# A change to a kernel

A Trainium2 kernel in Tile. Each change is traced through the code before it is run; then its result is given, and at the end why.

## The inputs

From the reference program:

~~~python
D_MODEL = 1024
BATCH = 1
SEQ = 256
DEPTH = 2
HEAD_DIM = 64
N_HEAD_SLOTS = D_MODEL // HEAD_DIM
MIX_WIDTH = N_HEAD_SLOTS * HEAD_DIM
HEADS_PER_MIXER = N_HEAD_SLOTS // 2
KV_HEADS = 2
GROUP = HEADS_PER_MIXER // KV_HEADS
HQ = HEADS_PER_MIXER * HEAD_DIM
KVW = KV_HEADS * HEAD_DIM
Q_BLOCK = 128
NSA_CMP_LEN = 32
NSA_CMP_STRIDE = 16
NSA_SEL_LEN = 64
NSA_SEL_TOP = 8
NSA_WINDOW = 512
NSA_FORCE = 1e4
SWA_WINDOW = 128
MOBA_BLOCK = 256
MOBA_TOP = 3
MOBA_Q_CHUNK = 32
REL_BUCKETS = 32
REL_MAX_DIST = 128
D_FF = ((8 * D_MODEL // 3 + 255) // 256) * 256
RMS_EPS = 1e-6
NEG = -1e30
AB_WIDTH = HQ + 6 * KVW + 3 * HEADS_PER_MIXER + HQ + 2 * KVW
CD_WIDTH = HQ + 2 * KVW + 3 * HQ
N_EVEN = (DEPTH + 1) // 2
N_ODD = DEPTH // 2
ATTN_HEADS = 8
ATTN_WIDTH = ATTN_HEADS * HEAD_DIM
GLA_HEADS = 4
GLA_DK = 64
GLA_DV = 128
GLA_K_WIDTH = GLA_HEADS * GLA_DK
GLA_V_WIDTH = GLA_HEADS * GLA_DV
GLA_GATE_RANK = 16
GLA_TAU = 16.0
GLA_CHUNK = 64
ROPE_THETA = 500000.0
def setup_inputs(seed=0):
    out = dict(first_inputs(seed))
    for name, value in second_inputs(seed + 1).items():
        if name != "x":
            out[name + "_2"] = value
    return out
def setup_inputs(seed=0):
    import zlib
    import numpy as np
    out = dict(_drawn_inputs(seed))
    spreads = {}
    factors = {'swa_sinks': 3.789}
    for name, (base, spread) in spreads.items():
        noise = np.random.default_rng([zlib.crc32(name.encode()), seed]).standard_normal(out[name].shape)
        drawn = base * np.exp(spread * noise) if base else spread * noise
        out[name] = __import__('jax').numpy.asarray(drawn.astype(out[name].dtype))
    for name, factor in factors.items():
        out[name] = (out[name] * factor).astype(out[name].dtype)
    return out
~~~

## The kernel

This version passes the check below. Parts that the changes do not touch are left out, as marked.

~~~python
import math
from contextlib import ExitStack
import numpy as np
import concourse.bass as bass
from concourse import mybir
import concourse._compat as _compat
def _warn_once_fixed(msg, *args, **kwargs):
    pass
_compat.warn_once_per_call_stack = _warn_once_fixed
_compat.log.warn_once_per_call_stack = _warn_once_fixed
F32 = mybir.dt.float32
F32R = mybir.dt.float32r
# ... lines 13 to 19 left out
P = 128
D = 1024
# ... lines 22 to 26 left out
INV8 = 0.125
# ... lines 28 to 53 left out
def _add(name, a):
    a = np.asarray(a, np.float32)
    full = np.zeros((P, a.shape[1]), np.float32)
# ... lines 57 to 115 left out
def _gateup(wg, wu):
    a = wg.reshape(2, 4, P, NU, 256)
# ... lines 118 to 120 left out
def _narrow(w):
# ... lines 122 to 127 stand in the diff
        pool = lambda name, bufs, **k: ctx.enter_context(tc.tile_pool(name=name, bufs=bufs, **k))
        self.cst = pool("cst", 1)
        self.raw = pool("raw", 2)
        self.whi = pool("whi", 4)
        self.wlo = pool("wlo", 4)
        self.h4 = pool("h4", 2)
        self.bs = pool("bs", 3)
        self.sm = pool("sm", 2)
        self.psY = [pool(f"psY{t}", 2, space=PSUM) for t in range(2)]
        self.psG = pool("psG", 2, space=PSUM)
        self.psT = pool("psT", 2, space=PSUM)
        self.dram = pool("dram", 1, space=DRAM)
        self.units = {}
        self.silu = None
    def pool(self, name):
        return self.tc.tile_pool(name=name, bufs=1, reuse_waits="tile")
    def w(self, name, shape, dt=F32, bufs=1):
        return self.ph.tile(list(shape), dt, name=name, tag=name, bufs=bufs)
# ... lines 146 to 148 left out
        return self.bs.tile(list(shape), F32, name=name, tag="junk")
    def small(self, name, shape, bufs=2):
        return self.sm.tile(list(shape), F32, name=name, tag=name, bufs=bufs)
    def tps(self, shape, name="pt"):
        return self.psT.tile(list(shape), F32, name=name, tag="pt")
# ... lines 154 to 165 left out
    def unit(self, src, shape, phase=False):
        nc = self.nc
        n = int(np.prod(shape))
        if phase:
            raw, hi, lo = self.w("draw", [P, 2048], F32, 2), *self.pair("d", [P, 2048], 2)
        else:
            raw = self.raw.tile([P, 2048], F32, name="raw", tag="raw")
            hi = self.whi.tile([P, 2048], F32R, name="whi", tag="whi")
            lo = self.wlo.tile([P, 2048], F32R, name="wlo", tag="wlo")
        nc.sync.dma_start(raw[:, :n], src)
        nc.scalar.activation(hi[:, :n], raw[:, :n], AF.Copy)
        nc.vector.tensor_sub(lo[:, :n], raw[:, :n], hi[:, :n].bitcast(F32))
        r = lambda x: x[:, :n].rearrange("p (k c) -> p k c", k=shape[0])
        return r(hi), r(lo)
# ... lines 180 to 185 left out
        return [(hi, lo)]
# ... lines 187 to 193 stand in the diff
        return self.units[key]
    def mm3(self, out, hT, k, wu, kk, start, stop, cs=None):
        hi, lo = hT[:2]
        wh, wl = wu
        wh, wl = (wh[:, kk], wl[:, kk]) if cs is None else (wh[:, kk, cs], wl[:, kk, cs])
        mm = self.nc.tensor.matmul
        mm(out, hi[:, k], wh, start=start, stop=False)
        mm(out, hi[:, k], wl, start=False, stop=False)
        mm(out, lo[:, k], wh, start=False, stop=stop)
    def proj(self, hT, W, ncol=512):
# ... lines 204 to 211 stand in the diff
        self.nc.scalar.activation(out, ps, AF.Copy, scale=scale)
    def rstd(self, v, n, tag):
# ... lines 214 to 217 left out
        nc.vector.tensor_scalar(y, a, -1.0, float(0x5F1FFFF9), op0=OP.mult, op1=OP.add)
        y = tl[:, 1]
        e = 1 + 3.1e-7
        for it, (c1, c0) in enumerate(((-0.703952253, 0.703952253 * 2.38924456), (-0.5 * e, 1.5 * e))):
# ... lines 222 to 231 left out
    def split(self, ps, hi, lo, scale=1.0):
        nc = self.nc
        nc.scalar.activation(hi, ps, AF.Copy, scale=scale)
        if isinstance(scale, float) and scale == 1.0:
            nc.vector.tensor_sub(lo, ps, hi.bitcast(F32))
        else:
            nc.vector.scalar_tensor_tensor(lo, ps, scale, hi.bitcast(F32), op0=OP.mult, op1=OP.subtract)
    def split_bd(self, ps, hi, lo, scale):
        sc = self.cap(scale)
        for half in range(2):
# ... lines 242 to 244 left out
    def meansq(self, src, tag):
# ... lines 246 to 250 left out
        v = self.small(f"v{tag}", [P, 1])
        nc.vector.scalar_tensor_tensor(v, acc[:, 0:1], EPS, acc[:, 1:2], op0=OP.add, op1=OP.add)
        return v
    def transposes(self, blocks, name="pt"):
        pt = self.tps([P, len(blocks), P], name)
        for k, b in enumerate(blocks):
            self.nc.tensor.transpose(pt[:, k], b, self.ident)
        return pt
    def pre_norm(self, t, m):
        nc = self.nc
        x = self.x[t]
        halves = [x[:, :512], x[:, 512:]]
# ... lines 263 to 268 stand in the diff
                src = self.junk("xn")
# ... lines 270 to 272 left out
            if m < 4:
                ht = self.junk("ht", [P, 4, P])
                s = self.scol[m][:, g * 4:g * 4 + 4]
                for k in range(4):
                    nc.scalar.activation(hi[:, g * 4 + k], pt[:, k], AF.Identity, scale=a[:, k:k + 1],
                                         bias=s[:, k:k + 1])
                    nc.vector.tensor_scalar(ht[:, k], pt[:, k], a[:, k:k + 1], s[:, k:k + 1],
                                            op0=OP.mult, op1=OP.add)
                nc.vector.tensor_sub(lo[:, g * 4:g * 4 + 4], ht, hi[:, g * 4:g * 4 + 4].bitcast(F32))
            else:
                for k in range(4):
                    self.split(pt[:, k], hi[:, g * 4 + k], lo[:, g * 4 + k], a[:, k:k + 1])
        if m >= 4:
# ... lines 286 to 291 stand in the diff
        x = self.x[t]
        yg = []
        for c in range(2):
            u = self.junk("yg")
            nc.vector.tensor_mul(u, y[c], self.gw[m][:, c * 512:c * 512 + 512])
            yg.append(u)
        r = self.rstd(v, 1, f"y{t}")
        for c in range(2):
            cs = slice(c * 512, c * 512 + 512)
            nc.vector.scalar_tensor_tensor(x[:, cs], yg[c], r, x[:, cs], op0=OP.mult, op1=OP.add)
            if m == self.upto - 1:
                nc.sync.dma_start(self.out[t * P:(t + 1) * P, cs], x[:, cs])
    def mod_chunk(self, m, ch, pool=None):
# ... lines 305 to 319 left out
        pt = self.tps([P, 512], "pm")
        if ch < 4:
# ... lines 322 to 326 left out
            else:
                t = self.small("msc", [P, 4])
                nc.vector.scalar_tensor_tensor(t, pt[:, :4], 1.0, self.col(f"bsc{m}")[:, o:o + 4],
                                               op0=OP.add, op1=OP.add)
                nc.vector.tensor_mul(self.acol[m][:, o:o + 4], t, self.col(f"nw{m}")[:, o:o + 4])
        else:
            o = (ch - 4) * 512
            if ch == 4:
# ... lines 335 to 340 left out
            nc.vector.tensor_mul(gw, gw, b)
# ... lines 342 to 347 stand in the diff
        nc.scalar.dma_start(tab, self.i["rel"])
# ... lines 349 to 351 left out
        pt = self.tps([P, 512], "pe")
# ... lines 353 to 357 left out
        self.big = [p.tile([P, 8, 256], F32, name=f"big{b}") for b, p in enumerate(self.bigp)]
        for b in range(2):
# ... lines 360 to 362 left out
            for k in range(4):
# ... lines 364 to 370 stand in the diff
        for n, (a, b) in enumerate(((q[0], k[0]), (q[0], k[1]), (q[1], k[0]))):
            nc.tensor.matmul(s, a, b[:, :, :nk], start=(n == 0), stop=(n == 2))
        pr = self.w(f"pr{t}", [P, 2, nk], F32, 2)
        st = self.small(f"st{t}", [P, 3, 2], 4)
        for half in range(2):
            nc.vector.tensor_tensor_reduce(pr[:, half], s[:, half], bias_of(half), -1.0,
                                           1e30 if sink is None else sink[half],
# ... lines 378 to 414 stand in the diff
            if r is None:
                nc.vector.tensor_mul(g, sg, pg[:, 256:])
            else:
                nc.vector.scalar_tensor_tensor(g, pg[:, 256:], r, sg, op0=OP.mult, op1=OP.mult)
            pt = self.transposes([g[:, k * P:(k + 1) * P] for k in range(2)], "pgt")
            gT = self.pair("g", [P, 2, P], 2)
            self.split(pt, *gT)
# ... lines 422 to 428 stand in the diff
            for t in range(2):
                for u, wu, wd in W:
                    tile(u, t, wu, wd)
# ... lines 432 to 442 stand in the diff
        nsink = self.w("nsink", [P, 8])
        nc.vector.tensor_scalar_mul(nsink, sink, -1.0)
        wg = self.small_unit(self.i["abg"], 24)
# ... lines 446 to 452 stand in the diff
        heads = lambda z, j: z.rearrange("p (a j) d -> p a j d", a=2)[:, :, j]
        stats = lambda z, j: z.rearrange("p (a j) -> p a j", a=2)[:, :, j]
        big = self.big
        def keys(n, pt, t):
# ... lines 457 to 479 stand in the diff
                    pt = ptk[:, 2 * i:2 * i + 2]
                    nc.vector.tensor_copy(k2[i][0:64, :, t * P:(t + 1) * P], pt[0:64])
                    if t == 0:
                        nc.vector.tensor_copy(k2[i][64:128, :, 0:P - 1], pt[64:128, :, 1:])
# ... lines 484 to 510 stand in the diff
                if b == 0:
                    nc.vector.tensor_mul(heads(oa[t], j), o, f)
                else:
                    for half in range(2):
# ... lines 515 to 557 stand in the diff
        ct = []
        for i in range(2):
            cw = self.w("cmpw", [P, 16, 64])
            nc.scalar.dma_start(cw, self.i["wk" if i == 0 else "wv"])
            kp = self.junk("kp", [P, 16, 2, 15])
            for g in range(2):
                for w in (0, 8):
                    src = k2[i][:, g, 2 * w:2 * w + 240].rearrange("p (n i) -> p i n", i=16)
# ... lines 566 to 570 left out
                                 stop=(l == 15))
# ... lines 572 to 577 stand in the diff
        half = self.cap("half")
        for g in range(2):
            self.split(pt[:, g * 15:g * 15 + 15], kc[0][:, g, :15], kc[1][:, g, :15], half[:, g:g + 1])
        for z in kc:
# ... lines 582 to 588 stand in the diff
    def nsa_cmp(self, t, q, gate, oa):
        nc = self.nc
        nb = 15 if t else 7
        kc, vbd = self.cmp
        s = self.yps(t, [P, 2, 4, 16], "psc")
        for j in range(4):
            for n, (a, b) in enumerate(((0, 0), (0, 1), (1, 0))):
# ... lines 596 to 598 left out
        nc.vector.tensor_add(z, s.rearrange("p a j n -> p (a j) n")[:, :, :nb],
                             self.big[0][:, :, (31 if t else 159)::16])
        mx = self.small("mxc", [P, 8])
        nc.vector.tensor_reduce(mx, z, axis=AX.X, op=OP.max)
        nc.vector.tensor_sub(z, z, mx.unsqueeze(2).broadcast_to([P, 8, nb]))
        pc = self.pcmp
        nc.scalar.activation(pc[:, :, :nb], z, AF.Exp)
        f = self.small("fc", [P, 8])
        nc.vector.tensor_reduce(f, pc[:, :, :nb], axis=AX.X, op=OP.add)
        nc.vector.reciprocal(f, f)
# ... lines 609 to 623 stand in the diff
        vd = [self.w(f"vd{t}", [P, 4, P]) for t in range(2)]
        oa = [self.w(f"oa{t}", [P, 8, 64]) for t in range(2)]
        ob = [self.w(f"ob{t}", [P, 8, 64]) for t in range(2)]
        flat = lambda z: z.rearrange("p h d -> p (h d)")
# ... lines 628 to 673 stand in the diff
        z = self.yps(t, [P, n, 2, P], "pz")
        for kt in range(n):
            for m, (a, b) in enumerate(((0, 0), (0, 1), (1, 0))):
                nc.tensor.matmul(z[:, kt], kd[kt][a], q[b], start=(kt + m == 0), stop=(m == 2), skip_group_check=True)
        sp = self.w(f"sp{t}", [P, n, 2, P])
        nc.scalar.activation(sp, z, AF.Abs)
        nc.scalar.activation(sp, sp, AF.Exp, scale=-1.0)
        nc.scalar.activation(sp, sp, AF.Ln, bias=1.0)
        nc.vector.scalar_tensor_tensor(sp, z, 0.0, sp, op0=OP.max, op1=OP.add)
        strict = lambda x: nc.gpsimd.affine_select(out=x, in_=x, pattern=[[0, 2], [1, P]], compare_op=OP.is_gt,
                                                   fill=0.0, base=0, channel_multiplier=-1)
# ... lines 685 to 690 stand in the diff
            for x in (hi, lo):
                nc.tensor.matmul(z[:, 0], self.nr[:, 1], x[:, 1], start=False, stop=(x is lo), skip_group_check=True)
# ... lines 693 to 705 stand in the diff
        gb = self.col(f"glab{l}")
# ... lines 707 to 710 left out
        gain = {}
        for n, tag in (("an", "macc"), ("gn", "gb")):
            gain[n] = self.bs.tile([P, 512], F32, name=n, tag=tag, bufs=1)
            nc.scalar.dma_start(gain[n], self.row_bcast(f"{n}{l}"))
        wl = self.small_unit(self.i["hylow"][l], 16)
        av = [self.w(f"av{t}", [P, 4, P]) for t in range(2)]
        gv = [self.w(f"gv{t}", [P, 4, P]) for t in range(2)]
        sg = [self.w(f"sgr{t}", [P, 512]) for t in range(2)]
        oa = [self.w(f"oa{t}", [P, 8, 64]) for t in range(2)]
        ob = [self.w(f"ob{t}", [P, 4, P]) for t in range(2)]
# ... lines 721 to 742 stand in the diff
            q[t, j] = self.pair(f"q{t}", [P, P], 2)
            ts = slice(t * P, t * P + P)
# ... lines 745 to 778 stand in the diff
        rp = self.cap("rope")[:, t * 32:t * 32 + 32]
        b = lambda c, n: c.unsqueeze(1).broadcast_to([P, 4, n])
        m = [self.small(f"rp{i}", [P, 4, 16]) for i in range(2)]
# ... lines 782 to 785 left out
    def gla_prep(self, t, st, hT, wl, wgu, gb):
# ... lines 787 to 789 left out
        pt = self.transposes([st[:, j * P:(j + 1) * P] for j in range(4)])
        for half in range(2):
            nc.scalar.activation(q[:, :, half], pt[:, :2], AF.Copy, scale=self.cap("half8")[:, half:half + 1])
        nc.vector.tensor_copy(k, pt[:, 2:])
        pr = self.junk("gpr", [P, 4, 64])
        nc.vector.scalar_tensor_tensor(pr.rearrange("p h d -> p (h d)"), st[:, :256], INV8, st[:, 256:],
# ... lines 796 to 802 stand in the diff
        nc.tensor.transpose(pt, gl, self.ident)
# ... lines 804 to 813 left out
        nc.scalar.activation(a, a, AF.Exp, scale=-1.0)
# ... lines 815 to 830 left out
    def gla_levels(self, t, gla):
        nc = self.nc
        g = gla[t]
# ... lines 834 to 837 left out
        for lv in range(1, 8):
            w, hf = 1 << lv, 1 << (lv - 1)
            n = P // w
            blk = lambda z: z.rearrange("p c (n w) -> p c n w", w=w)
# ... lines 842 to 854 stand in the diff
            pp = self.tps([P, 4, 64], "pgp")
            for p in range(2):
                nc.tensor.matmul(pp[:, 2 * p:2 * p + 2], X[:, p], Y[:, p], start=True, stop=True)
            if lv == 7:
                nc.vector.tensor_copy(at[0:64, :, 64:], pp[0:64])
# ... lines 860 to 865 stand in the diff
                nc.tensor.matmul(pp[:, 2 * p:2 * p + 2], gla[0]["x"][:, p], g["x"][:, p], start=True, stop=True)
            g["ax"] = self.w("gax", [P, 4, P])
            nc.scalar.activation(g["ax"], pp, AF.Copy)
    def gla_out(self, t, gla, gv, sg, ob):
        nc = self.nc
        o = self.yps(t, [P, 4, P], "pgo")
        for h in range(4):
            if t:
                nc.tensor.matmul(o[:, h], gla[1]["ax"][:, h], gv[0][:, h], start=(h == 0), stop=False,
                                 skip_group_check=True)
            nc.tensor.matmul(o[:, h], gla[t]["at"][:, h], gv[t][:, h], start=(t == 0 and h == 0), stop=True,
                             skip_group_check=True)
        ss = self.small("ss4", [P, 4])
        for h in range(4):
            junk = self.junk("sqj")
            nc.scalar.activation(junk[:, :P], o[:, h], AF.Square, accum_out=ss[:, h:h + 1])
        nc.vector.tensor_scalar(ss, ss, 1.0 / 128.0, EPS, op0=OP.mult, op1=OP.add)
        r = self.rstd(ss, 4, f"g{t}")
        nc.vector.tensor_mul(ob, o, r.unsqueeze(2).broadcast_to([P, 4, P]))
        ob = ob.rearrange("p h d -> p (h d)")
        nc.vector.tensor_mul(ob, ob, sg)
# ... lines 887 to 895 stand in the diff
        self.cols = self.cst.tile([P, NCOL], F32, name="cols")
        nc.sync.dma_start(self.cols, self.i["cols"])
        self.x = []
        for t in range(2):
            x = self.cst.tile([P, D], F32, name=f"x{t}")
            nc.scalar.dma_start(x, self.i["x"][t * P:(t + 1) * P, :])
            self.x.append(x)
# ... lines 903 to 910 left out
        big = [ExitStack(), ExitStack()]
        self.bigp = [b.enter_context(self.pool(f"big{k}")) for k, b in enumerate(big)]
        with self.pool("boot") as boot, self.tc.tile_pool(name="bootraw", bufs=4, reuse_waits="tile") as br:
# ... lines 914 to 924 stand in the diff
            if m in (0, 2):
                big[1 - m // 2].close()
        for b in big:
            b.close()
# ... lines 929 to 961 stand in the diff
def _layout(g):
    a = {n: np.asarray(v) for n, v in g.items()}
# ... lines 964 to 995 left out
    cmp = lambda v: v.reshape(16, 2, 64, 64).transpose(1, 2, 0, 3).reshape(P, 16, 64)
    r["wk"], r["wv"] = cmp(a["nsa_cmp_wk"][0]), cmp(a["nsa_cmp_wv"][0])
    w = a["w_in_cd"][0]
    parts = [v.reshape(D, 4, P) for v in (pairs(w[:, :512]), w[:, 768:1280], w[:, 1280:1792], w[:, 1792:])]
# ... lines 1000 to 1003 left out
    for v in w:
        parts = [z.reshape(D, 4, P) for z in (v[:, :512], v[:, 512:1024], v[:, 1024:1536], v[:, 2048:2560])]
# ... lines 1006 to 1017 left out
def kernel(**inputs):
# ... lines 1019 to 1022 left out
    arrays, ins = {}, {}
    for name, a in _layout(inputs).items():
        arrays[f"in_{name}"] = a
        ins[name] = nc.dram_tensor(f"in_{name}", a.shape, mybir.dt.from_np(a.dtype), kind="ExternalInput").ap()
# ... lines 1027 to 1031 left out
~~~

## The check

Each version is built for the chip and then run in the instruction-level simulator with its race detector on. The run must end, and the outputs must be finite and agree with the reference within bounds. A version can fail by a data race, a semaphore race, a deadlock, NaN or inf, wrong values, a read of memory that it has not written, or a refusal by the build. The simulator fills memory that was never written with NaN and refuses most reads of bytes that still belong to an earlier tile. Tile gives a tile its slot at its first write; tiles of one tag take their slots in the order in which the code first writes them, while other ready work may be reordered; a deadlock over slots is found when the kernel is built. The race detector takes semaphore waits and drains, with what follows from them, as order. Queue order serves between TensorE's matmuls and transposes, except in the row-tile case below; on another engine it does not order a compute instruction's write after an earlier compute instruction's read, whatever the distance. It also counts as data races, when nothing orders them, two engines on one PSUM bank and 32-partition quadrant, reads included; two matmuls from different row tiles of one tiling mode into one bank and quadrant; and two Pool instructions in which different Q7 cores both read or both write the same 16 partitions, the cores being counted from each operand's start partition. A wait on an engine's compute instruction covers its earlier compute instructions. Most reads of SBUF or PSUM bytes last written under another tensor's name are refused, padding included.

## Change 1, to the kernel above

~~~diff
--- before.py
+++ after.py
@@ -122,6 +122,58 @@
     return w.reshape(8, P, -1).transpose(1, 0, 2).reshape(P, -1)
 def _col(v):
     return v.reshape(-1, P).T
+def exhaust(gen):
+    for _ in gen:
+        pass
+def weave(*lanes):
+    lanes = list(lanes)
+    while lanes:
+        lanes = [g for g in lanes if next(g, exhaust) is not exhaust]
+def delayed(n, gen):
+    for _ in range(n):
+        yield
+    yield from gen
+def chain(makers):
+    prev = None
+    for make in makers:
+        g = make()
+        next(g)
+        if prev:
+            exhaust(prev)
+        yield
+        next(g)
+        yield
+        prev = g
+    exhaust(prev)
+class Dense:
+    def __init__(self, fetch, items):
+        self.items = [(key, weights, gen) for key, weights, gen in items]
+        self.fetch, self.done = fetch, set()
+        self.lane = self.steps()
+    def steps(self):
+        keys = []
+        for _, w, _ in self.items:
+            if w is not None and w not in keys:
+                keys.append(w)
+        prev = None
+        if keys:
+            self.fetch(*keys[0])
+        for key, w, gen in self.items:
+            if w in keys[:-1]:
+                self.fetch(*keys[keys.index(w) + 1])
+            next(gen)
+            yield
+            if prev:
+                exhaust(prev[1])
+                self.done.add(prev[0])
+            next(gen)
+            yield
+            prev = key, gen
+        exhaust(prev[1])
+        self.done.add(prev[0])
+    def need(self, key):
+        while key not in self.done:
+            next(self.lane, None)
 class Builder:
     def __init__(self, ctx, tc, ins, out, upto=8):
         self.tc, self.nc, self.i, self.out, self.upto = tc, tc.nc, ins, out, upto
@@ -187,7 +239,9 @@
     def fetch(self, name, u=None):
         key = (name, u)
         if key not in self.units:
-            if u is None:
+            if name.startswith("wo"):
+                self.units[key] = [self.unit(self.i[name][n], (2, 1024)) for n in range(4)]
+            elif u is None:
                 self.units[key] = [self.unit(self.i[name], (8, 256))]
             else:
                 self.units[key] = [self.unit(self.i[name][2 * u + h], (4, 512)) for h in range(2)]
@@ -204,8 +258,17 @@
         pg = self.psG.tile([P, 512], F32, name="pg", tag="pg")[:, :ncol]
         per = 8 // len(W)
         for k in range(8):
+            if k == 4:
+                yield
             self.mm3(pg, hT, k, W[k // per], k % per, k == 0, k == 7)
         return pg
+    def proj_now(self, *a):
+        g = self.proj(*a)
+        while True:
+            try:
+                next(g)
+            except StopIteration as e:
+                return e.value
     def evac(self, out, ps, hT=None, scale=1.0):
         if hT is not None and hT[2] is not None:
             scale = hT[2]
@@ -263,6 +326,7 @@
         hi, lo = self.hpair()
         if m < 4:
             r = self.rstd(self.meansq(halves, "x"), 1, f"x{t}")
+            yield
         for g in range(2):
             src = halves[g]
             if m < 4:
@@ -286,6 +350,13 @@
             r = self.rstd(self.meansq(halves, "x"), 1, f"x{t}")
             return hi, lo, r
         return hi, lo, None
+    def pre_norm_now(self, t, m):
+        g = self.pre_norm(t, m)
+        while True:
+            try:
+                next(g)
+            except StopIteration as e:
+                return e.value
     def post_norm(self, t, m, y):
         nc = self.nc
         v = self.meansq(y, "y")
@@ -342,6 +413,11 @@
     def load_gw(self, m):
         self.gw[m] = self.bs.tile([P, D], F32, name="gw", tag="gw", bufs=1)
         self.nc.scalar.dma_start(self.gw[m], self.row_bcast(f"pw{m}"))
+    def mod_lane(self, chunks):
+        for m, ch in chunks:
+            self.mod_chunk(m, ch)
+            for _ in range(3):
+                yield
     def bias_tables(self, boot):
         nc = self.nc
         tab = boot.tile([32, 16], F32, name="tab")
@@ -364,7 +440,7 @@
                 pt = self.tps([P, 2, 256], "pflip")
                 nc.tensor.matmul(pt, self.cap("flip"), m[:, 2 * k:2 * k + 2], start=True, stop=True)
                 nc.scalar.activation(self.big[b][:, 2 * k:2 * k + 2], pt, AF.Copy)
-    def attn_pair(self, t, q, k, v_of, bias_of, sink=None):
+    def attn_pair(self, t, q, k, v_of, bias_of, end, sink=None):
         nc = self.nc
         nk = (t + 1) * P
         s = self.yps(t, [P, 2, nk], "ps")
@@ -378,37 +454,46 @@
                                            op0=OP.add, op1=OP.min, accum_out=st[:, 0, half:half + 1])
             nc.scalar.activation(pr[:, half], pr[:, half], AF.Exp, scale=-1.0, bias=st[:, 0, half:half + 1],
                                  accum_out=st[:, 1, half:half + 1])
+        yield
         nb = 2 * (t + 1)
         pt = self.transposes([pr[:, b // (t + 1), (b % (t + 1)) * P:(b % (t + 1) + 1) * P] for b in range(nb)], "ppt")
         ps = self.w(f"pts{t}", [P, nb, P], F32, 2)
         nc.scalar.activation(ps, pt, AF.Copy)
+        yield
         o = self.yps(t, [P, 2, 64], "po")
         for half in range(2):
             for kt in range(t + 1):
                 nc.tensor.matmul(o[:, half], ps[:, half * (t + 1) + kt], v_of(kt, half),
                                  start=(half + kt == 0), stop=(kt == t), skip_group_check=True)
-        return o, st
+        end(o, st)
     def normalise(self, out, o, st):
         nc = self.nc
         nc.vector.reciprocal(st[:, 2], st[:, 1])
         nc.vector.tensor_mul(out, o, st[:, 2].unsqueeze(2).broadcast_to([P, 2, 64]))
-    def out_proj(self, t, parts, W):
+    def finish(self, t, m, parts, nxt):
+        W = self.fetch(f"wo{m // 2}")
         hT = self.hpair()
         for g in range(2):
             pt = self.transposes([parts[g][:, k * P:(k + 1) * P] for k in range(4)])
             self.split(pt, hT[0][:, g * 4:g * 4 + 4], hT[1][:, g * 4:g * 4 + 4])
+        yield
         y = [self.yps(t, [P, 512], f"y{c}") for c in range(2)]
         order = [(k, c) for c in range(2) for k in range(8)] if t == 0 else [(k, c) for k in range(8) for c in range(2)]
-        for k, c in order:
+        for n, (k, c) in enumerate(order):
             self.mm3(y[c], hT, k, W[k // 2], k % 2, k == 0, k == 7, slice(c * 512, c * 512 + 512))
-        return y
+            if n % 4 == 3:
+                yield
+        self.post_norm(t, m, y)
+        yield
+        if m < self.upto - 1:
+            nxt[t] = yield from self.pre_norm(t, m + 1)
     def ffn(self, m, hT, hook=None):
         nc = self.nc
         wi, wo = f"fi{m // 2}", f"fo{m // 2}"
         y = [[self.yps(t, [P, 512], f"y{t}{c}") for c in range(2)] for t in range(2)]
         def tile(u, t, W, Wd):
             r = hT[t][2]
-            pg = self.proj(hT[t], W)
+            pg = self.proj_now(hT[t], W)
             sg = self.w("sg", [P, 256], F32, 2)
             self.silu = nc.scalar.activation(sg, pg[:, :256], AF.Silu, scale=1.0 if r is None else r)
             g = self.w("g", [P, 256], F32, 2)
@@ -422,7 +507,7 @@
             for c, k in ((0, 0), (0, 1), (1, 0), (1, 1)):
                 self.mm3(y[t][c], gT, k, Wd, k, u == 0 and k == 0, u == NU - 1 and k == 1,
                          slice(c * 512, c * 512 + 512))
-        nxt = []
+        nxt = [None, None]
         groups = [(0, 1)] + [(u,) for u in range(2, NU - 2)] + [(NU - 2, NU - 1)]
         for us in groups:
             W = [(u, self.fetch(wi, u), self.unit(self.i[wo][u], (2, 1024), True)) for u in us]
@@ -432,11 +517,11 @@
                 if us[-1] == NU - 1:
                     self.post_norm(t, m, y[t])
                     if m < self.upto - 1:
-                        nxt.append(self.pre_norm(t, m + 1))
+                        nxt[t] = self.pre_norm_now(t, m + 1)
             if hook:
                 hook(us[-1])
         return nxt
-    def mixer_ab(self, hT, after):
+    def mixer_ab(self, hT, m):
         nc = self.nc
         sink = self.w("sink", [P, 8])
         nc.scalar.dma_start(sink, self.row_bcast("sink"))
@@ -446,7 +531,7 @@
         kbd = {n: self.pair(f"bd{n}", [P, 2, 256]) for n in "swb"}
         k2 = [self.w(f"k2{i}", [P, 2, 256]) for i in range(2)]
         vt = [self.w(f"vt{t}", [P, 3, P]) for t in range(2)]
-        gate, qa, qb = [None, None], [None, None], [None, None]
+        gate, qa, qb = [None, None], [None, None], {}
         oa = [self.w(f"oa{t}", [P, 8, 64]) for t in range(2)]
         ob = [self.w(f"ob{t}", [P, 8, 64]) for t in range(2)]
         flat = lambda z: z.rearrange("p h d -> p (h d)")
@@ -457,23 +542,34 @@
             ts = slice(t * P, t * P + P)
             self.split_bd(pt, kbd[n][0][:, :, ts], kbd[n][1][:, :, ts], "half")
         def project(u, t):
-            pg = self.proj(hT[t], self.fetch("abi", u))
-            st = self.w("st", [P, 512])
-            self.evac(st, pg)
+            pg = yield from self.proj(hT[t], self.fetch("abi", u))
+            st = self.w("st", [P, 512], F32, 2)
             if u == 0:
-                nc.gpsimd.tensor_copy(vt[t][:, 0], st[:, 128:256])
-                nc.gpsimd.tensor_copy(vt[t][:, 1], st[:, 384:512])
-                pt = self.transposes([st[:, 0:128], st[:, 256:384]])
+                blocks = lambda z: z.rearrange("p (n c) -> p n c", c=P)
+                self.evac(blocks(st[:, :256]), blocks(pg)[:, 0::2])
+                self.evac(vt[t][:, 0:2], blocks(pg)[:, 1::2])
+                yield
+                pt = self.transposes([st[:, 0:128], st[:, 128:256]])
                 keys("s", pt[:, 0], t)
                 keys("w", pt[:, 1], t)
             elif u == 1:
+                self.evac(st, pg)
+                yield
                 qa[t] = self.pair("qa", [P, 4, P], 2)
                 self.split(self.transposes([st[:, j * P:(j + 1) * P] for j in range(4)]), *qa[t], INV8)
+                pg = self.proj_now(hT[t], wg, 24)
+                e = self.small("ge", [P, 24])
+                nc.scalar.activation(e, pg, AF.Exp, scale=-1.0)
+                nc.vector.tensor_scalar_add(e, e, 1.0)
+                gate[t] = self.small(f"gate{t}", [P, 8, 3], 1)
+                nc.vector.reciprocal(gate[t].rearrange("p h b -> p (h b)"), e)
             else:
-                nc.gpsimd.tensor_copy(vt[t][:, 2], st[:, 384:512])
+                self.evac(st[:, :384], pg[:, :384])
+                self.evac(vt[t][:, 2], pg[:, 384:])
                 dup = self.junk("dup", [P, 4, 2, 64])
                 nc.gpsimd.tensor_copy(dup, st[:, :256].rearrange("p (g d) -> p g d", g=4).unsqueeze(2)
                                       .broadcast_to([P, 4, 2, 64]))
+                yield
                 keys("b", self.transposes([st[:, 256:384]])[:, 0], t)
                 ptk = self.transposes([dup[:, g].rearrange("p a d -> p (a d)") for g in range(4)])
                 for i in range(2):
@@ -484,27 +580,16 @@
                     else:
                         nc.vector.tensor_copy(k2[i][64:128, :, P - 1:255], pt[64:128])
         def project_qb(c, t):
-            pg = self.proj(hT[t], self.fetch(f"abq{c}"), 256)
-            st = self.w("st", [P, 512])
+            pg = yield from self.proj(hT[t], self.fetch(f"abq{c}"), 256)
+            st = self.w("st", [P, 512], F32, 2)
             self.evac(st[:, :256], pg)
-            if qb[t] is None:
-                qb[t] = {}
+            yield
             q = self.pair("qb", [P, 2, P], 3)
             self.split(self.transposes([st[:, j * P:(j + 1) * P] for j in range(2)]), *q, INV8)
             for j in range(2):
-                qb[t][2 * c + j] = [z[:, j] for z in q]
-        def gates(t):
-            pg = self.proj(hT[t], wg, 24)
-            e = self.small("ge", [P, 24])
-            nc.scalar.activation(e, pg, AF.Exp, scale=-1.0)
-            nc.vector.tensor_scalar_add(e, e, 1.0)
-            gate[t] = self.small(f"gate{t}", [P, 8, 3], 1)
-            nc.vector.reciprocal(gate[t].rearrange("p h b -> p (h b)"), e)
-        def full(t, b):
-            for j in range(4):
-                o, st = self.attn_pair(t, [z[:, j] for z in qa[t]], kbd["sw"[b]],
-                                       lambda kt, half: vt[kt][:, b, half * 64:half * 64 + 64],
-                                       lambda half: big[0][:, half * 4 + j, (0 if t else P):256])
+                qb[t, 2 * c + j] = [z[:, j] for z in q]
+        def full(t, b, j):
+            def end(o, st):
                 nc.vector.reciprocal(st[:, 2], st[:, 1])
                 nc.vector.tensor_mul(st[:, 2], st[:, 2], stats(gate[t][:, :, 1 + b], j))
                 f = st[:, 2].unsqueeze(2).broadcast_to([P, 2, 64])
@@ -515,43 +600,43 @@
                         h = half * 4 + j
                         nc.vector.scalar_tensor_tensor(oa[t][:, h], o[:, half], st[:, 2, half:half + 1], oa[t][:, h],
                                                        op0=OP.mult, op1=OP.add)
+            def make():
+                dense.need((1, t))
+                return self.attn_pair(t, [z[:, j] for z in qa[t]], kbd["sw"[b]],
+                                      lambda kt, half: vt[kt][:, b, half * 64:half * 64 + 64],
+                                      lambda half: big[0][:, half * 4 + j, (0 if t else P):256], end)
+            return make
         def window(t, j):
-            o, st = self.attn_pair(t, qb[t][j], kbd["b"],
-                                   lambda kt, half: vt[kt][:, 2, half * 64:half * 64 + 64],
-                                   lambda half: big[1][:, half * 4 + j, (0 if t else P):256],
-                                   [nsink[:, half * 4 + j:half * 4 + j + 1] for half in range(2)])
-            es = self.small("es", [P, 2])
-            nc.vector.tensor_add(es, st[:, 0], stats(sink, j))
-            nc.scalar.activation(es, es, AF.Exp)
-            nc.vector.tensor_add(st[:, 1], es, st[:, 1])
-            self.normalise(heads(ob[t], j), o, st)
-        for u, t in ((0, 0), (1, 0), (0, 1), (1, 1)):
-            project(u, t)
-            if u == 1:
-                gates(t)
-        self.fetch("abi", 2)
-        full(0, 0)
-        full(0, 1)
-        for t in range(2):
-            project(2, t)
-        self.fetch("abq0")
-        full(1, 0)
-        full(1, 1)
-        self.nsa_compress(k2)
-        for t in range(2):
-            project_qb(0, t)
-        self.fetch("abq1")
-        for t in range(2):
-            self.nsa_cmp(t, qa[t], gate[t], oa[t])
-        for j in range(2):
-            for t in range(2):
-                window(t, j)
-        for t in range(2):
-            project_qb(1, t)
-        for t in range(2):
-            for j in range(2, 4):
-                window(t, j)
-            after(t, [flat(oa[t]), flat(ob[t])])
+            def end(o, st):
+                es = self.small("es", [P, 2])
+                nc.vector.tensor_add(es, st[:, 0], stats(sink, j))
+                nc.scalar.activation(es, es, AF.Exp)
+                nc.vector.tensor_add(st[:, 1], es, st[:, 1])
+                self.normalise(heads(ob[t], j), o, st)
+            def make():
+                dense.need((f"q{j // 2}", t))
+                return self.attn_pair(t, qb[t, j], kbd["b"],
+                                      lambda kt, half: vt[kt][:, 2, half * 64:half * 64 + 64],
+                                      lambda half: big[1][:, half * 4 + j, (0 if t else P):256], end,
+                                      [nsink[:, half * 4 + j:half * 4 + j + 1] for half in range(2)])
+            return make
+        def compressed(t):
+            def make():
+                dense.need("cmp")
+                return self.nsa_cmp(t, qa[t], gate[t], oa[t])
+            return make
+        def lane(t):
+            yield from chain([full(t, b, j) for b in range(2) for j in range(4)] + [compressed(t)]
+                             + [window(t, j) for j in range(4)])
+            yield from self.finish(t, m, [flat(oa[t]), flat(ob[t])], nxt)
+        nxt = [None, None]
+        items = [((u, t), ("abi", u), project(u, t)) for t in range(2) for u in range(2)]
+        items += [((2, t), ("abi", 2), project(2, t)) for t in range(2)]
+        items += [("cmp", None, self.nsa_compress(k2))]
+        items += [((f"q{c}", t), (f"abq{c}", None), project_qb(c, t)) for c in range(2) for t in range(2)]
+        dense = Dense(self.fetch, items + [("end", (f"wo{m // 2}", None), iter((0, 0)))])
+        weave(lane(0), delayed(6, lane(1)), dense.lane, self.mod_lane([(0, 4), (0, 5)] + [(1, ch) for ch in range(4)]))
+        return nxt
     def nsa_compress(self, k2):
         nc = self.nc
         pe = self.col("pe")
@@ -572,6 +657,7 @@
             o = self.w(f"ckv{i}", [30, 2, 64])
             nc.vector.tensor_copy(o, pt[:30].unsqueeze(1).broadcast_to([30, 2, 64]))
             ct.append(o)
+            yield
         pt = self.tps([P, 30], "pkc")
         nc.tensor.transpose(pt, ct[0].rearrange("p a d -> p (a d)"), self.ident[:30, :30])
         kc = self.pair("kc", [P, 2, 16])
@@ -582,7 +668,7 @@
             nc.vector.tensor_scalar_mul(z[:, :, 15:16], half.unsqueeze(2), 0.0)
         vr = self.tps([P, 64], "pvr")
         nc.tensor.matmul(vr, self.cap("rep", 30), ct[1][:, 0], start=True, stop=True)
-        vbd = self.w("vbd", [P, 8, 64])
+        vbd = self.w("cmpw", [P, 8, 64])
         nc.vector.tensor_mul(vbd, vr.unsqueeze(1).broadcast_to([P, 8, 64]),
                              self.cap("hmask").unsqueeze(2).broadcast_to([P, 8, 64]))
         self.cmp = kc, vbd
@@ -609,15 +695,17 @@
         if t == 0:
             nc.vector.tensor_scalar_mul(f, f, self.cap("valid"))
         nc.vector.tensor_mul(f, f, gate[:, :, 0])
+        yield
         pt = self.transposes([pc.rearrange("p h n -> p (h n)")], "ppc")
         pcT = self.junk("pcT", [P, P])
         nc.scalar.activation(pcT, pt[:, 0], AF.Copy)
+        yield
         o = self.yps(t, [P, 8, 64], "poc")
         nc.tensor.matmul(o, pcT, vbd, start=True, stop=True)
         tmp = self.junk("otmp", [P, 8, 64])
         nc.vector.tensor_mul(tmp, o, f.unsqueeze(2).broadcast_to([P, 8, 64]))
         nc.vector.tensor_add(oa, oa, tmp)
-    def mixer_cd(self, hT, after):
+    def mixer_cd(self, hT, m):
         nc = self.nc
         kbd = self.pair("bd", [P, 2, 256])
         vc = [self.w(f"vc{t}", [P, P]) for t in range(2)]
@@ -628,46 +716,54 @@
         heads = lambda z, j: z.rearrange("p (a j) d -> p a j d", a=2)[:, :, j]
         qc, qd, kd = {}, {}, {}
         def keys(t):
-            pg = self.proj(hT[t], self.fetch("cdk"), 256)
+            pg = yield from self.proj(hT[t], self.fetch("cdk"), 256)
             st = self.w("st", [P, 384], F32, 2)
             self.evac(st[:, :128], pg[:, :128])
             self.evac(vc[t], pg[:, 128:])
+            yield
             ts = slice(t * P, t * P + P)
             self.split_bd(self.transposes([st[:, :128]])[:, 0], kbd[0][:, :, ts], kbd[1][:, :, ts], "half")
         def project(j, t):
-            pg = self.proj(hT[t], self.fetch("cdi", j))
+            pg = yield from self.proj(hT[t], self.fetch("cdi", j))
             st = self.w("st", [P, 384], F32, 2)
             self.evac(st, pg[:, :384])
             self.evac(vd[t][:, j], pg[:, 384:])
+            yield
             pt = self.transposes([st[:, k * P:(k + 1) * P] for k in range(3)])
             qc[t, j], qd[t, j], kd[t, j] = (self.pair(f"qc{t}", [P, P], 2), self.pair(f"qd{t}", [P, 2, P], 2),
                                             self.pair(f"kd{t}", [P, P], 2))
+            self.split(pt[:, 0], *qc[t, j], INV8)
             self.split_bd(pt[:, 1], *qd[t, j], "half8")
             self.split(pt[:, 2], *kd[t, j])
-            self.split(pt[:, 0], *qc[t, j], INV8)
         def moba(t, j):
-            o, st = self.attn_pair(t, qc[t, j], kbd, lambda kt, half: vc[kt][:, half * 64:half * 64 + 64],
-                                   lambda half: self.big[0][:, half * 4 + j, (0 if t else P):256])
-            self.normalise(heads(oa[t], j), o, st)
-        def attend(j):
-            for t in range(2):
-                self.stick(t, qd[t, j], [kd[kt, j] for kt in range(t + 1)], [vd[kt][:, j] for kt in range(t + 1)],
-                           ob[t][:, 2 * j:2 * j + 2])
-                moba(t, j)
+            return self.attn_pair(t, qc[t, j], kbd, lambda kt, half: vc[kt][:, half * 64:half * 64 + 64],
+                                  lambda half: self.big[0][:, half * 4 + j, (0 if t else P):256],
+                                  lambda o, st: self.normalise(heads(oa[t], j), o, st))
+        def lane(t):
+            for j in range(4):
+                dense.need((j, t))
+                a = moba(t, j)
+                b = self.stick(t, qd[t, j], [kd[kt, j] for kt in range(t + 1)], [vd[kt][:, j] for kt in range(t + 1)],
+                               ob[t][:, 2 * j:2 * j + 2])
+                next(a)
+                next(b)
+                yield
+                next(a)
+                yield
+                exhaust(a)
+                yield
+                next(b)
+                yield
+                exhaust(b)
+            yield from self.finish(t, m, [flat(oa[t]), flat(ob[t])], nxt)
+        nxt = [None, None]
+        items = []
         for t in range(2):
-            keys(t)
-            project(0, t)
-        for j in range(1, 4):
-            self.fetch("cdi", j)
-            attend(j - 1)
-            for t in range(2):
-                project(j, t)
-        j = 3
-        for t in range(2):
-            self.stick(t, qd[t, j], [kd[kt, j] for kt in range(t + 1)], [vd[kt][:, j] for kt in range(t + 1)],
-                       ob[t][:, 2 * j:2 * j + 2])
-            moba(t, j)
-            after(t, [flat(oa[t]), flat(ob[t])])
+            items += [(("k", t), ("cdk", None), keys(t)), ((0, t), ("cdi", 0), project(0, t))]
+        items += [((j, t), ("cdi", j), project(j, t)) for j in range(1, 4) for t in range(2)]
+        dense = Dense(self.fetch, items + [("end", (f"wo{m // 2}", None), iter((0, 0)))])
+        weave(lane(0), delayed(3, lane(1)), dense.lane, self.mod_lane([(2, 4), (2, 5)]))
+        return nxt
     def stick(self, t, q, kd, vd, out):
         nc = self.nc
         n = t + 1
@@ -685,6 +781,7 @@
         strict(sp[:, t])
         hi, lo = self.pair(f"sp{t}", [P, n, 2, P])
         self.split(sp, hi, lo)
+        yield
         for x in (hi, lo):
             nc.tensor.matmul(z, self.nr[:, 0], x, start=False, stop=(t == 0 and x is lo), skip_group_check=True)
         if t:
@@ -693,13 +790,14 @@
         w = self.w(f"sw{t}", [P, n, 2, P])
         nc.scalar.activation(w, z, AF.Exp)
         strict(w[:, t])
+        yield
         o = self.yps(t, [P, 2, 64], "pos")
         for half in range(2):
             for kt in range(n):
                 nc.tensor.matmul(o[:, half], w[:, kt, half], vd[kt][:, half * 64:half * 64 + 64],
                                  start=(half + kt == 0), stop=(kt == n - 1), skip_group_check=True)
         nc.scalar.activation(out, o, AF.Copy)
-    def mixer_hybrid(self, l, hT, after):
+    def mixer_hybrid(self, l, hT, m):
         nc = self.nc
         wgu = self.w("wgu", [16, 256])
         nc.scalar.dma_start(wgu, self.i["gup"][l])
@@ -721,22 +819,27 @@
         flat = lambda z: z.rearrange("p h d -> p (h d)")
         dil = self.cap("dil")
         gla, q, k = [None, None], {}, {}
+        def project_gate(t):
+            pg = yield from self.proj(hT[t], self.fetch("hyi", l * 6 + 1))
+            self.silu = nc.scalar.activation(sg[t], pg, AF.Silu, scale=hT[t][2])
+            yield
+            if t:
+                table.append(self.exp_set())
+            nc.vector.tensor_mul(sg[t], sg[t], gain["gn"])
         def project_gla(t):
-            pg = self.proj(hT[t], self.fetch("hyi", l * 6))
+            pg = yield from self.proj(hT[t], self.fetch("hyi", l * 6))
             st = self.w("st", [P, 512], F32, 2)
             self.evac(st, pg, hT[t])
+            yield
             gla[t] = self.gla_prep(t, st, hT[t], wl, wgu, gb)
-        def project_gate(t):
-            pg = self.proj(hT[t], self.fetch("hyi", l * 6 + 1))
-            self.silu = nc.scalar.activation(sg[t], pg, AF.Silu, scale=hT[t][2])
-            nc.vector.tensor_mul(sg[t], sg[t], gain["gn"])
         def project(j, t):
-            pg = self.proj(hT[t], self.fetch("hyi", l * 6 + 2 + j))
+            pg = yield from self.proj(hT[t], self.fetch("hyi", l * 6 + 2 + j))
             st = self.w("st", [P, 512], F32, 2)
             self.evac(st[:, :256], pg[:, :256], hT[t])
             self.evac(av[t][:, j], pg[:, 256:384], hT[t])
             self.evac(gv[t][:, j], pg[:, 384:], hT[t])
             self.rope(t, st[:, :256])
+            yield
             pt = self.transposes([st[:, i * P:(i + 1) * P] for i in range(2)])
             if t == 0:
                 k[j] = self.pair("kbd", [P, 2, 256], 2)
@@ -745,34 +848,37 @@
             self.split(pt[:, 0], *q[t, j], INV8)
             self.split_bd(pt[:, 1], k[j][0][:, :, ts], k[j][1][:, :, ts], "half")
         def dilated(t, j):
-            o, st = self.attn_pair(t, q[t, j], k[j], lambda kt, half: av[kt][:, j, half * 64:half * 64 + 64],
-                                   lambda half: dil[:, (0 if t else P):256])
-            self.normalise(oa[t][:, 2 * j:2 * j + 2], o, st)
-        def finish(t):
+            def make():
+                dense.need((j, t))
+                return self.attn_pair(t, q[t, j], k[j], lambda kt, half: av[kt][:, j, half * 64:half * 64 + 64],
+                                      lambda half: dil[:, (0 if t else P):256],
+                                      lambda o, st: self.normalise(oa[t][:, 2 * j:2 * j + 2], o, st))
+            return make
+        def levels(t):
+            dense.need(("gla", t))
+            yield from self.gla_levels(t, gla)
+        def lane(t):
+            yield from chain([dilated(t, j) for j in range(4)])
+            exhaust(lev[t])
+            self.gla_out(t, gla, gv, sg[t], ob[t])
             s1 = self.small("s1", [P, 1])
             junk = self.junk("sqj")
             nc.scalar.activation(junk, flat(oa[t]), AF.Square, accum_out=s1)
             nc.vector.tensor_scalar(s1, s1, 1.0 / 512.0, EPS, op0=OP.mult, op1=OP.add)
             r = self.rstd(s1, 1, f"a{t}")
             nc.vector.scalar_tensor_tensor(flat(oa[t]), flat(oa[t]), r, gain["an"], op0=OP.mult, op1=OP.mult)
-            after(t, [flat(oa[t]), flat(ob[t])])
-        for u, t in ((0, 0), (1, 0), (0, 1), (1, 1)):
-            (project_gate if u else project_gla)(t)
-        self.fetch("hyi", l * 6 + 2)
+            yield
+            yield from self.finish(t, m, [flat(oa[t]), flat(ob[t])], nxt)
+        nxt, table = [None, None], []
+        items = []
         for t in range(2):
-            self.gla_levels(t, gla)
-            project(0, 0) if t == 0 else None
-        project(0, 1)
-        for j in range(1, 4):
-            self.fetch("hyi", l * 6 + 2 + j)
-            for t in range(2):
-                dilated(t, j - 1)
-            for t in range(2):
-                project(j, t)
-        for t in range(2):
-            self.gla_out(t, gla, gv, sg[t], ob[t])
-            dilated(t, 3)
-            finish(t)
+            items += [(("gate", t), ("hyi", l * 6 + 1), project_gate(t)), (("gla", t), ("hyi", l * 6), project_gla(t))]
+        items += [((j, t), ("hyi", l * 6 + 2 + j), project(j, t)) for j in range(4) for t in range(2)]
+        dense = Dense(self.fetch, items + [("end", (f"wo{m // 2}", None), iter((0, 0)))])
+        lev = [levels(t) for t in range(2)]
+        dense.need(("gla", 1))
+        weave(lane(0), delayed(3, lane(1)), dense.lane, *lev)
+        return nxt
     def rope(self, t, st):
         nc = self.nc
         x = st.rearrange("p (h d) -> p h d", h=4)[:, :, 0:16]
@@ -796,7 +902,7 @@
                                        op0=OP.mult, op1=OP.mult)
         dg = self.small(f"gdg{t}", [P, 4], 1)
         nc.vector.tensor_reduce(dg, pr, axis=AX.X, op=OP.add)
-        pg = self.proj(hT, wl, 16)
+        pg = self.proj_now(hT, wl, 16)
         gl = self.small("glow", [P, 16])
         self.evac(gl, pg, hT)
         pt = self.tps([16, P], "pgl")
@@ -842,13 +948,13 @@
             lo = lambda z: blk(z)[:, :, :, :hf]
             up = lambda z: blk(z)[:, :, :, hf:]
             ref = blk(B)[:, :, :, hf - 1:hf].broadcast_to([P, 2, n, hf])
-            E = self.w("gD", [P, 2, P])
+            E = self.w("gD", [P, 2, P], F32, 2)
             nc.vector.tensor_sub(lo(E), ref, lo(B))
             nc.vector.tensor_sub(up(E), up(B), ref)
             nc.scalar.activation(E, E, AF.Exp, scale=1.0 / 16.0)
-            X = self.w("gX", [P, 2, P])
+            X = self.w("gX", [P, 2, P], F32, 2)
             nc.vector.tensor_mul(X, E, k)
-            Y = self.w("gY", [P, 2, 2, 64])
+            Y = self.w("gY", [P, 2, 2, 64], F32, 2)
             for p in range(2):
                 nc.vector.tensor_mul(Y[:, p].rearrange("p a (n c) -> p a n c", n=n), up(q[:, p]),
                                      up(E)[:, p].unsqueeze(1).broadcast_to([P, 2, n, hf]))
@@ -860,6 +966,7 @@
             else:
                 nc.vector.copy_predicated(up(at), self.masks[:, lv - 1].rearrange("p h (n c) -> p h n c", n=n),
                                           pp.rearrange("p h (n c) -> p h n c", n=n))
+            yield
         if t:
             pp = self.tps([P, 4, P], "pgc")
             for p in range(2):
@@ -887,9 +994,11 @@
     def exp_set(self):
         ins = self.nc.scalar.preload_act_table_set("natural_log_exp_and_others")
         if self.silu is not None:
-            self.tc.add_manual_dep(ins.ins, self.silu.ins.name,
-                                   mybir.DependencyInfo(mybir.DependencyClass.NoSync, mybir.DependencyReason.DATA),
-                                   reason="table order")
+            self.after(ins, self.silu)
+        return ins
+    def after(self, a, b):
+        self.tc.add_manual_dep(a.ins, b.ins.name, mybir.DependencyInfo(mybir.DependencyClass.NoSync,
+                                                                       mybir.DependencyReason.DATA), reason="order")
     def run(self):
         nc = self.nc
         self.gw = {}
@@ -914,11 +1023,11 @@
             for ch in (2, 3, 0, 1):
                 self.mod_chunk(0, ch, br)
             self.bias_tables(boot)
-        hT = [self.pre_norm(t, 0) for t in range(2)]
+        hT = [self.pre_norm_now(t, 0) for t in range(2)]
         for m in range(self.upto):
             if m >= 4:
                 self.load_gw(m)
-            if m % 2 == 0:
+            if m in (0, 2):
                 self.exp_set()
             with self.pool(f"ph{m}") as self.ph:
                 hT = self.sublayer(m, hT)
@@ -929,33 +1038,15 @@
     def sublayer(self, m, hT):
         if m % 2:
             hook = None
-            if m == 1:
-                chunks = [(2, ch) for ch in range(6)] + [(3, ch) for ch in range(4)]
+            if m < 4:
+                chunks = [(m, 4), (m, 5)] + ([(2, ch) for ch in range(4)] + [(3, ch) for ch in range(4)] if m == 1 else [])
                 hook = lambda u: [self.mod_chunk(*chunks.pop(0)) for _ in range(2 if u == 1 else 1) if chunks]
             return self.ffn(m, hT, hook)
-        nxt, wout = [], []
-        def after(t, parts):
-            if t == 0:
-                wout.extend(self.unit(self.i[f"wo{m // 2}"][u], (2, 1024)) for u in range(4))
-                if m == 0:
-                    for ch in range(4, 6):
-                        self.mod_chunk(0, ch)
-                    for ch in range(4):
-                        self.mod_chunk(1, ch)
-            y = self.out_proj(t, parts, wout)
-            self.post_norm(t, m, y)
-            if m < self.upto - 1:
-                nxt.append(self.pre_norm(t, m + 1))
-            if t and m < 4:
-                for ch in (4, 5):
-                    self.mod_chunk(m + 1, ch)
         if m == 0:
-            self.mixer_ab(hT, after)
-        elif m == 2:
-            self.mixer_cd(hT, after)
-        else:
-            self.mixer_hybrid((m - 4) // 2, hT, after)
-        return nxt
+            return self.mixer_ab(hT, m)
+        if m == 2:
+            return self.mixer_cd(hT, m)
+        return self.mixer_hybrid((m - 4) // 2, hT, m)
 def _program(tc, ins, out, upto=8):
     with ExitStack() as ctx:
         Builder(ctx, tc, ins, out, upto).run()
~~~

### Trace

1. The hunks, in the diff's order.
 - New `exhaust`, `weave`, `delayed`, `chain` and `Dense` fix the order in which instructions are written.
 - `fetch` gains "wo" keys with four units. `proj` and `pre_norm` become generators, with `_now` forms. `mod_lane` is new.
 - `attn_pair` takes `end` and yields twice. `out_proj` becomes `finish`. `ffn` fills `nxt[t]`.
 - `mixer_ab`: "st" gets 2 slots, `vt` is evacuated straight from PSUM, `qb` is keyed by `(t, j)`, and lanes plus `Dense` replace the straight order.
 - `nsa_compress` yields once per `i`, and `vbd` moves to tag "cmpw". `nsa_cmp` yields twice.
 - `mixer_cd`, `stick`, `mixer_hybrid`: the same lane form.
 - `gla_levels`: tags gD, gX, gY get 2 slots and it yields per level. `exp_set`, `run` and `sublayer` are rearranged.

2. `weave` and `chain`. A finished lane gives back the default `exhaust` and is dropped. `chain` calls `next(g)` on the new item, exhausts the old one, yields, calls `next(g)` again and yields. Each item therefore gets two calls before its remainder is run. `dense.need` advances `dense.lane` from inside `lane(0)` or `lane(1)`, never from inside the dense generator, so no generator re-enters itself.

3. `Dense.steps`, the order by hand. For item n the code runs `next(gen)`, yields, runs `exhaust(prev[1])`, adds the previous key to `done`, runs `next(gen)` and yields. So the first part of item n is written before the last part of item n-1. That suits only an item whose first part reads nothing from the last part of its predecessor. For a `project`, the first part is four `mm3` calls on `hT` and weights, which qualifies.

4. Weight slots in `mixer_ab`. The keys are abi0, abi1, abi2, abq0, abq1, wo0. The tags whi and wlo have 4 slots, and each abi key takes two. Item (1,0) fetches abi2, which needs abi0's slots, while item (0,1) still reads abi0. Can that lock? The second `next` of (0,1) finishes its projection using psG, `hT` and an "st" slot freed by the transposes of (0,0). None of these waits for abi2, so the first write of abi2 merely waits. At item q1/0 the fourth wo unit waits for abq1's reader q1/1. The `pg` of q1/1 reuses the slot of q0/1, evacuated earlier, so no printed edge closes a cycle there.

5. The "qb" tag has 3 slots and four `project_qb` items. The fourth split waits for the readers of q0/0, windows (0,0) and (0,1), which are written a few rounds later. One psT slot may be held meanwhile while the other still serves the lanes. The slots come from a free pool, so this gives no certain lock.

6. The `vt` evacuations. `blocks(pg)[:, 0::2]` takes columns 0:128 and 256:384, and `blocks(pg)[:, 1::2]` takes 128:256 and 384:512. These match the old copies into `vt[t][:, 0]` and `vt[t][:, 1]`. `st[:, 0:128]` and `st[:, 128:256]` are then the two key blocks. ScalarE reads PSUM and writes SBUF, which the Trainium skill's PSUM page allows, where the earlier GpSimd copies read SBUF.

7. `nsa_compress` as a Dense item. The items around it are (2,0), (2,1), "cmp", q0/0. Does the first part of "cmp" need the last part of (2,1)?
 - `project(2, 1)` has its first yield in `proj` at k == 4. Its second comes after `nc.gpsimd.tensor_copy(dup, ...)`. Only after that second yield does it run `keys("b", ...)`, `ptk = self.transposes(...)` and `nc.vector.tensor_copy(k2[i][0:64, :, t * P:(t + 1) * P], pt[0:64])`, then `k2[i][64:128, :, P - 1:255]`.
 - When item "cmp" begins, (2,1) has had exactly two calls of `next`. Its `k2` writes are therefore not yet written.
 - Item "cmp" starts with `next(gen)`. The one added yield stands after `ct.append(o)`, so that first call runs the whole trip i = 0. The old version called the function plainly, so the lines left out hold no yield.
 - Trip i = 0 takes `src = k2[i][:, g, 2 * w:2 * w + 240]`: columns 0 to 239 for w = 0 and 16 to 255 for w = 8, on all partitions.
 - The only `k2[0]` writes so far come from (2,0): columns 0 to 127 on partitions 0:64, and 0 to 126 on 64:128. Item (2,0) was exhausted inside item (2,1), so that half is in place.
 - Columns 128 to 239 on partitions 0:64, and 127 to 239 on 64:128, have no writer before this read.
 - `exhaust(prev[1])`, which writes them, is the next dense step.

8. Could Tile's dependencies repair that order? Tile records accesses in traced order. A read traced before a write becomes a write-after-read edge, so the later `k2` write waits for the read. Nothing makes the read wait. Could a lane have finished (2,1) earlier? Only `Dense.steps` advances that generator, so no. Trip i = 1 runs in the second `next`, after the exhaust, and sees a full `k2[1]`. The fault is confined to `k2[0]`, on every schedule.

9. Is `k2` filled elsewhere? It is `self.w(f"k2{i}", [P, 2, 256])` in the phase pool, and the printed code has no memset of it. The top column, 255, on partitions 64:128 was unwritten before too. The range `n`, `i` of 15 blocks of 16 starting at 16 names column 255, and lines 566 to 570 are left out, so whether the passing code reads it on those partitions is not shown. That question does not touch columns 128 to 239 on partitions 0:64, which are written only by t = 1.

10. Remaining places. `vbd` on "cmpw" follows both `cw` tiles, is smaller, and is written whole. `self.pcmp` is used by lane 0 at about round 17 and by lane 1 at least six rounds later. In `mixer_cd`, `moba(t, j)` needs (j, t), whose done mark follows the keys that lane reads. In `stick` and `gla_levels` the yields fall between complete steps. In `mixer_hybrid`, `project(0, 1)` writes into `k[j]` after t = 0 creates it.

11. Weighing. The slot waits of steps 4 and 5 are at most possible faults. The read in step 7 is certain and lies in the first mixer. It meets bytes that no instruction has written under the name k20. The forecast is a read of unwritten memory at `nsa_compress`, trip i = 0.

Verdict before the run: it reads memory that it has not written, or goes out of bounds (chance of passing: 4 in 100).

### Result

The version read memory that it had not written, or went out of bounds.

~~~text
RuntimeError: Attempt to read data for sbuf tensor k20_368 (id: 74) accessed memory that's potentially conflicting with
  - mrev1_228 (line 436, 
~~~

## Trying a fix

Step 7 found this fault. `k20_368` in the message is its `k2[0]`; `mrev1_228`, after which the message is cut, is the tensor in conflict. A repair must write `k2` first. An opening `yield` in `nsa_compress` does so, and `Dense` stays unchanged for other items.

~~~diff
--- before.py
+++ after.py
@@ -639,4 +639,5 @@
         return nxt
     def nsa_compress(self, k2):
+        yield
         nc = self.nc
         pe = self.col("pe")
~~~

The first call on "cmp" now writes nothing, `exhaust(prev[1])` completes both `k2` tiles, and the second call runs trip 0. Trip 1 and the tail follow the first half of q0/0, before "cmp" is marked done. No tile is added; the new order could still lock over PSUM slots, and later mixers have not been reached by the run. No second reader ahead of its writer shows in the other items, so a pass is likely. Chance of passing: 80 in 100.

The patched version passed the check.

The pass confirms that opening `nsa_compress` with an empty call cures the fault: trip i = 0 is now written after the copies that fill `k2`. It confirms that the new order builds without a slot lock; the patched version was not run on a chip. What changes is the place of the two trips: trip 0, with the first `cw` load, is written one dense step later and trip 1 two, while the tail stays where it was. The lanes and `Dense` stay, and the printed code shows no second place to mend.

## Why change 1 failed

The rule, from `Dense.steps`: an item's first part must read nothing that its predecessor's last part writes. Before the change, `self.nsa_compress(k2)` was a plain call after both `project(2, t)` calls had returned, so the writes were traced ahead of the reads. A chip would be harmed too: by the code, the compressed keys would be computed from stale bytes.

The trace in hindsight. Step 7 decided it, and step 8 closed the way out through dependencies; both hold. Step 2 is too narrow where it says that `dense.need` is called from inside `lane(0)` or `lane(1)`: in `mixer_hybrid` the `levels` generators and the body itself call it too. Its conclusion stands, because none of these calls comes from inside the dense generator. Steps 4 and 5 left slot locks as possible; the patched version has the same slots and item order and builds, which settles them for the build. Step 9's column 255 on partitions 64:128 rested on left-out lines; no printed write covers it, and the patched version is not refused there, so it is likely only named by the view and not read.

To carry over. When straight-line code becomes generators that a scheduler starts before the previous one ends, check for each item that what runs up to its first yield reads nothing that the predecessor has still to write at that point.
